# A change to a kernel

A Trainium2 kernel in raw Bass. Each change is traced through the code before it is run; then its result is given, and at the end why.

## The inputs

From the reference program:

~~~python
D_MODEL = 1024
BATCH = 1
SEQ = 256
DEPTH = 2
D_MIX = D_MODEL
HG_HEADS = 4
HG_DK = 64
HG_DV = 64
HG_QK = HG_HEADS * HG_DK
HG_W = HG_HEADS * HG_DV
GD_HEADS = 4
GD_DK = 128
GD_DV = 128
GD_QK = GD_HEADS * GD_DK
GD_W = GD_HEADS * GD_DV
RG_W = D_MIX - HG_W - GD_W
RG_BLOCKS = 4
RG_BD = RG_W // RG_BLOCKS
RG_C = 8.0
CONV_W = 4
D_FF = 2816
CHUNK = 64
EPS = 1e-6
SPLIT_SIZES = (HG_QK, HG_QK, HG_W, HG_W, GD_QK, GD_QK, GD_W, GD_W, GD_HEADS, GD_HEADS, RG_W, RG_W)
SPLIT_POINTS = tuple(int(p) for p in np.cumsum(SPLIT_SIZES)[:-1])
N_IN = int(sum(SPLIT_SIZES))
DEPTH_2 = 1
PLE_DIM = 256
RET_HEADS = 4
RET_QK_DIM = 256
RET_V_DIM = 512
RET_CHUNK = 128
RET_ROPE_BASE = 10000.0
DIL_GROUPS = ((128, 1), (512, 4), (2048, 16))
DIL_SLOTS = 8
DIL_HEAD_DIM = 64
DIL_BLOCK = 128
ROPE_THETA = 500000.0
ROPE_DIM = DIL_HEAD_DIM // 4
D_FF_2 = 4 * D_MODEL
RET_QK_W = RET_HEADS * RET_QK_DIM
RET_V_W = RET_HEADS * RET_V_DIM
DIL_HEADS = len(DIL_GROUPS) * DIL_SLOTS
def setup_inputs(seed=0):
    out = dict(first_inputs(seed))
    for name, value in second_inputs(seed + 1).items():
        if name != "x":
            out[name + "_2"] = value
    return out
def setup_inputs(seed=0):
    import zlib
    import numpy as np
    out = dict(_drawn_inputs(seed))
    spreads = {}
    factors = {'hg_norm_w': 4.696,
     'gd_norm_w': 3.373,
     'rg_br': 6.645,
     'rg_bi': 4.56,
     'norm_ffn2': 3.65,
     'b_gate_2': 8.0,
     'g_post_mix_2': 4.082,
     'g_pre_mlp_2': 12.963,
     'g_post_mlp_2': 19.656,
     'g_pre_ple_2': 33.549,
     'b_ple_gate_2': 64.0,
     'g_post_ple_2': 25.806}
    for name, (base, spread) in spreads.items():
        noise = np.random.default_rng([zlib.crc32(name.encode()), seed]).standard_normal(out[name].shape)
        drawn = base * np.exp(spread * noise) if base else spread * noise
        out[name] = jnp.asarray(drawn.astype(out[name].dtype))
    for name, factor in factors.items():
        out[name] = (out[name] * factor).astype(out[name].dtype)
    return out
~~~

## The kernel

This version passes the check below. Parts that the changes do not touch are left out, as marked.

~~~python
from contextlib import ExitStack
import numpy as np
import concourse.bass as bass
from concourse import mybir
ALU = mybir.AluOpType
ACT = mybir.ActivationFunctionType
AX = mybir.AxisListType
F32 = mybir.dt.float32
F32R = mybir.dt.float32r
I32 = mybir.dt.int32
P = 128
T = 256
NT = T // P
D = 1024
KD = D // P
# ... lines 16 to 18 left out
PANEL = KD * PC
# ... lines 20 to 23 left out
HP = P // 2
# ... lines 25 to 27 left out
DIL_G, DIL_S, DIL_D = 3, 8, 64
DIL_HALF = DIL_D // 4 // 2
RAW_SLOTS, SPLIT_SLOTS, OP_SLOTS = 3, 2, 4
AHEAD = ("gd_ss", "spread", "rg_scan", "hg_prep")
EARLY = 2
# ... lines 33 to 89 left out
def build(nc, ap, out, stop_at=None):
    ctx = ExitStack()
    with ctx:
# ... lines 93 to 95 left out
        def sem(name):
            if name not in sems:
                sems[name] = ctx.enter_context(nc.semaphore(name))
            return sems[name]
        raw = sb("raw", [P, RAW_SLOTS, PANEL])
        w_hi = sb("w_hi", [P, SPLIT_SLOTS, PANEL], F32R)
        w_lo = sb("w_lo", [P, SPLIT_SLOTS, PANEL], F32R)
        u_hi = sb("u_hi", [P, KD, T], F32R)
        u_lo = sb("u_lo", [P, KD, T], F32R)
        op_hi = sb("op_hi", [P, OP_SLOTS, 2 * T], F32R)
        op_lo = sb("op_lo", [P, OP_SLOTS, 2 * T], F32R)
        x = sb("x", [P, KD, T])
        u32 = sb("u32", [P, KD, T])
        sq = sb("sq", [P, KD, T])
# ... lines 110 to 112 left out
        cols = sb("cols", [P, NCOL])
# ... lines 114 to 120 left out
        acc = ctx.enter_context(nc.psum_tensor("acc", [P, KD * T], F32))
# ... lines 122 to 127 left out
        def c(name, i=0, n=1, rows=P):
            o = COL_AT[name] + i
            return cols[0:rows, o:o + n]
# ... lines 131 to 135 left out
        def view(at, *shape):
            n = int(np.prod(shape))
            v = arena[:, at:at + n]
# ... lines 139 to 182 left out
        halves = [slice(0, HP), slice(HP, P)]
        def gained_chunk(t, n_ops, b):
            return t[:, (n_ops + b) % OP_SLOTS, :].rearrange("p (a t) -> p a t", t=T)
# ... lines 186 to 204 left out
        ya = view(13568, KD, T)
# ... lines 206 to 209 left out
        sga = view(0, KD, T)
        yb = view(2048, KD, T)
        gate_t = view(2048, KD, T)
# ... lines 213 to 218 left out
        schedule, panels, ops = [], [], []
        bank_users = []
        n_col = n_act = n_dve = n_row = 0
        count = {"norm": 0, "fill": 0, "x": 0, "normed": 0, "group": 0}
# ... lines 223 to 225 left out
        def panel(src, kt, ncols, kind, xop, ready, **more):
            nonlocal n_col, n_act, n_dve, n_row
            r = dict(p=len(panels), src=src, kt=kt, nc=ncols, kind=kind, xop=xop, ready=ready, **more)
            if kind != "row" and early[0]:
                n_scaled[0] += 1
                r.update(xop=g_op(early[1]["ops"]), ready=[], gained=count["fill"] if early[0] == EARLY else None, scaled=n_scaled[0],
                         norm=count["norm"], fill=early[1], half=EARLY - early[0])
# ... lines 233 to 245 left out
            panels.append(r)
            schedule.append(("panel", r))
            return r
        def wide(w, c0, ready, dst):
            nonlocal n_col, n_act
            for half in range(2):
                get = (lambda kk, half=half: u_op(4 * half + kk))
                r = dict(p=len(panels), src=w[:, 4 * half:4 * half + 4, c0:c0 + 2 * PC], kt=KD // 2, nc=2 * PC, kind="W",
                         xop=get, ready=ready, half=half, c=n_col, by="act", dst=dst)
                panels.append(r)
                schedule.append(("panel", r))
            for m in range(NT):
                n_act += 1
                bank_users.append(("act", n_act))
                n_col += 1
            r["n"] = n_act
            return r
        def step(name, **more):
            schedule.append((name, dict(panel=len(panels), nx=count["x"], op=len(ops), **more)))
        def g_op(n_ops):
            def get(kk):
                return tuple(gained_chunk(t, n_ops, kk // 2)[:, kk % 2, :] for t in (op_hi, op_lo))
            return get
        def u_op(kk):
            return u_hi[:, kk, :], u_lo[:, kk, :]
        def fill(**more):
            count["fill"] += 1
# ... lines 273 to 285 stand in the diff
            count["x"] += 1
            step("x_update", kind=kind, group=count["group"], **more)
            if kind in ("half", "whole"):
                acc_reader[0] = ("x_updated", 4 * count["x"])
            if kind == "post":
                count["normed"] += 1
                acc_reader[0] = ("acc_normed", count["normed"])
        def operand(src, ready):
            r = dict(r=len(ops), src=src, ready=ready)
            ops.append(r)
            return r
        def op_tiles(r):
            def get(kk):
                s = r["r"] % OP_SLOTS
                return op_hi[:, s, T * kk:T * kk + T], op_lo[:, s, T * kk:T * kk + T]
            return get
        def kpn(w):
            return w.rearrange("(k p) n -> p k n", p=P)
        def row_gemm_panel(w, i, r, first, last, base=None):
            if r is not None:
                ready = [("op_ready", r["r"] + 1)]
                r["panel"] = len(panels)
                get = op_tiles(r)
            else:
                ready = base[0]
                get = (lambda kk, i=i: base[1](2 * i + kk))
            if first and acc_reader[0]:
                ready = ready + [acc_reader[0]]
            panel(kpn(w)[:, 2 * i:2 * i + 2, :], 2, D, "row", get, ready, first=first, last=last)
            if last:
                count["group"] += 1
        def ffn(layer, gain, gate, up, down):
            f = pre_norm(gain, KD * layer)
            n = D_FF // PC
            todo = None
            for i in range(n):
                g = panel(kpn(gate)[:, :, i * PC:(i + 1) * PC], KD, PC, "A", u_op, [("u_ready", 4 * f)],
                          by="act", evac=("silu_h", len(ops)))
                if (layer, i, gain) == (0, 1, "norm_ffn1"):
                    step("setup")
                if (layer, i, gain) == (0, 2, "norm_ffn1"):
                    step("setup_rest")
                if i:
                    step("op_lo", r=todo)
                u = panel(kpn(up)[:, :, i * PC:(i + 1) * PC], KD, PC, "A", u_op, [], by="dve",
# ... lines 331 to 334 left out
                step("op_hi", r=r)
                todo = r
            step("op_lo", r=todo)
            row_gemm_panel(down, n - 1, todo, n == 1, True)
            x_update("half")
        def mixer(l):
            f = pre_norm("norm_mix", KD * l)
            w = kpn(ap["w_in"][l])
            ready = [("u_ready", 4 * f)]
            def cp(c0, n, kind, evac, by="act"):
                return panel(w[:, :, c0:c0 + n], KD, n, kind, u_op, ready, by=by, evac=evac)["n"]
            def y_operand(i, ready):
                r = operand(u32[:, 2 * i:2 * i + 2, :].rearrange("p a b -> p (a b)"), [ready])
                step("op_hi", r=r)
                step("op_lo", r=r)
# ... lines 350 to 409 left out
            x_update("whole")
# ... lines 411 to 420 left out
        def second_block():
            n = norm_sum("x")
            x_update("final", norm=n)
# ... lines 424 to 428 left out
            def cp(c0, kind, evac):
                return panel(w[:, :, c0:c0 + PC], KD, PC, kind, u_op, ready, by="act", evac=evac)["n"]
# ... lines 431 to 447 left out
            for h in range(RET_H):
# ... lines 449 to 456 left out
                for i in range(2):
                    r = operand(ry[h % 2][:, 2 * i:2 * i + 2, :].rearrange("p a b -> p (a b)"), [("ret_y_ready", h + 1)])
                    step("op_hi", r=r)
                    step("op_lo", r=r)
# ... lines 461 to 481 left out
            for i in range(4):
                r = panel(w[:, :, 10752 + i * PC:10752 + (i + 1) * PC], KD, PC, "A", u_op, [], by="act",
# ... lines 484 to 488 left out
            for i in range(2):
                r = operand(u32[:, 2 * i:2 * i + 2, :].rearrange("p a b -> p (a b)"), [("dil_ot", i + 1)])
                step("op_hi", r=r)
                step("op_lo", r=r)
# ... lines 493 to 499 left out
            for i in range(4):
                e = cp(11776 + i * PC, "A", ("gate_bias", sga[:, 2 * i:2 * i + 2, :], "b_gate_2", KD + 2 * i, None))
                step("mixed", i=i, evac=e, dil_op=rs_dil)
                r = operand(u32[:, 2 * i:2 * i + 2, :].rearrange("p a b -> p (a b)"), [("mixed_ready", i + 1)])
                step("op_hi", r=r)
                step("op_lo", r=r)
# ... lines 506 to 508 left out
            n = norm_sum("acc")
            x_update("post", norm=n, gain="g_post_mix_2")
# ... lines 511 to 515 left out
            for i in range(16):
                panel(kpn(ap["w_up_2"][0])[:, :, i * PC:(i + 1) * PC], KD, PC, "A", u_op,
                      [("u_ready", 4 * f)], by="act", evac=("relu", len(ops)))
                step("relu2", r=len(ops), evac=n_act)
                if i == 1:
                    step("op_hi", r=todo)
                    step("op_lo", r=todo)
                if i:
                    row_gemm_panel(ap["w_down_2"][0], i - 1, todo, i == 1, False)
                r = operand(hid[:, len(ops) % 2, :], [("hid_ready", i + 1)] + [("panel_used", len(panels) + 1)] * (i == 0))
                todo = r
                if i:
                    step("op_hi", r=r)
                    step("op_lo", r=r)
            row_gemm_panel(ap["w_down_2"][0], 15, todo, False, True)
            p_op = operand(p32.rearrange("p a b -> p (a b)"), [("p_loaded", 16)])
            step("op_hi", r=p_op)
            step("op_lo", r=p_op)
            n = norm_sum("acc")
            x_update("post", norm=n, gain="g_post_mlp_2")
# ... lines 536 to 539 left out
            for i in range(4):
                e = panel(kpn(ap["w_ple_gate_2"][0])[:, :, i * PC:(i + 1) * PC], KD, PC, "A", u_op,
# ... lines 542 to 544 left out
            n = norm_sum("gated")
            x_update("post_gated", norm=n, gain="g_post_ple_2")
        if stop_at in (None, "first", "mix2", "mlp2"):
            second_block()
        for i, (what, r) in enumerate(schedule):
            if what == "x_update":
                r["gained"] = next((w for w, _ in schedule[i + 1:] if w in ("gained", "norm_sum")), None) == "gained"
        n_x, n_panels = count["x"], len(panels)
        def split_view(t, r):
            return t[:, r["p"] % SPLIT_SLOTS, 0:r["kt"] * r["nc"]]
# ... lines 555 to 557 left out
        def bank_done(eng, r, b):
            if b < 3:
                eng.wait_ge(sem("acc_bank"), 3 * (r["group"] - 1) + b + 1)
# ... lines 561 to 570 left out
        def angles(eng, link, ang, turns, o, part, shift_turns, shift):
# ... lines 572 to 575 left out
            link(ts(turns, turns, magic, None, ALU.subtract))
# ... lines 577 to 587 left out
        def _(sp):
            for b in range(4):
                sp.dma_start(x[:, 2 * b:2 * b + 2, :], ap["x_t"][:, 2 * b:2 * b + 2, :]).then_inc(sem(f"x_loaded{b}"), 16)
                if b == 0:
                    sp.dma_start(cols[:, :], ap["columns"]).then_inc(sem("cols_loaded"), 16)
            for what, r in schedule:
                if what == "panel":
                    p = r["p"]
                    if p == RAW_SLOTS:
                        sp.dma_start(cst[:, :], ap["constants"]).then_inc(sem("cst_loaded"), 16)
                        sp.dma_start(rg_w[:, :], ap["rg_w"]).then_inc(sem("rg_w_loaded"), 16)
                    if p >= RAW_SLOTS:
                        sp.wait_ge(sem("w_hi_ready"), p - RAW_SLOTS + 1)
                        sp.wait_ge(sem("w_lo_ready"), p - RAW_SLOTS + 1)
                    dst = raw[:, p % RAW_SLOTS, 0:r["kt"] * r["nc"]].rearrange("p (k n) -> p k n", k=r["kt"])
                    sp.dma_start(dst, r["src"]).then_inc(sem(f"raw_loaded{p % RAW_SLOTS}"), 16)
# ... lines 604 to 607 left out
        def _(pool):
# ... lines 609 to 641 left out
            def rope(r):
# ... lines 643 to 646 left out
                for i in range(2):
# ... lines 648 to 653 left out
                    tt(x1, x1, b, ALU.subtract)
# ... lines 655 to 675 left out
        def _(pe):
            def mm(o, a, b, start=True, stop=True):
                return pe.matmul(o, a, b, start=start, stop=stop, skip_group_check=True)
            def gemm(r):
# ... lines 680 to 683 left out
                u_ready = dict(r["ready"]).get("u_ready")
                if r["kind"] not in ("row", "W") and r["c"] >= 3:
                    col_bank_free(pe, r["c"] - 3)
                pe.wait_ge(sem("w_hi_ready"), p + 1)
                pe.wait_ge(sem("w_lo_ready"), p + 1)
                wh = split_view(w_hi, r).rearrange("p (k n) -> p k n", k=r["kt"])
                wl = split_view(w_lo, r).rearrange("p (k n) -> p k n", k=r["kt"])
                if r["kind"] == "row":
                    order = [(kk, m) for kk in range(r["kt"]) for m in range(KD)]
                    if r["last"]:
                        order = [(kk, m) for b in range(4) for kk in range(r["kt"]) for m in (2 * b, 2 * b + 1)]
                    for kk, m in order:
                        xh, xl = r["xop"](kk)
                        o = acc[:, T * m:T * m + T]
                        m_ = slice(P * m, P * m + P)
# ... lines 699 to 701 left out
                        if r["last"] and kk == r["kt"] - 1 and m % 2 and m < KD - 1:
                            last.then_inc(sem("acc_bank"), 1)
                elif r["kind"] == "W":
                    for m in range(NT):
# ... lines 706 to 708 left out
                        m_ = slice(P * m, P * m + P)
# ... lines 710 to 716 left out
                else:
                    for m in range(max(r["nc"] // P, 1)):
                        o = colb[:, r["c"] % 3, T * m:T * m + T]
                        for kk in range(r["kt"]):
                            xh, xl = r["xop"](kk)
                            if m == 0 and kk % 2 == 0 and r.get("gained"):
                                pe.wait_ge(sem("gained"), 4 * (r["gained"] - 1) + kk // 2 + 1)
                            if m == 0 and kk % 2 == 0 and u_ready:
                                pe.wait_ge(sem("u_ready"), u_ready - 3 + kk // 2)
                            m_ = slice(P * m, P * m + P)
# ... lines 727 to 732 left out
                            if m == 0 and kk % 2 and r.get("gained"):
                                sums(r["norm"], kk // 2)
                last.then_inc(sem("panel_used"), 1)
            def sums(n, b):
# ... lines 737 to 739 left out
                for kk in (2 * b, 2 * b + 1):
                    last = mm(aux[:, 0:T], ones, sq[:, kk, :], kk == 0, kk == KD - 1)
                if b == 3:
                    last.then_inc(sem("norm_summed"), 1)
            def norm_sum(r):
                if r["next"] != "fill":
                    for b in range(4):
                        sums(r["n"], b)
# ... lines 748 to 783 left out
            def gd_x0(r):
                l = r["l"]
                for j in range(NT):
                    pe.wait_ge(sem("gd_x"), 2 * l + j + 1)
                    for h in range(GD_H):
                        for b in halves:
                            at = slice(HP * h, HP * h + HP)
                            last = mm(bank[j][b, at], xx[b, j, 1, at], ident[b, b])
                    last.then_inc(sem("gd_x0"), 1)
            def gd_y(r):
                l, i = r["l"], r["i"]
                for j in range(NT):
                    pe.wait_ge(sem("gd_xx"), 12 * l + 2 * (i - 1) + j + 1)
                    for h in range(GD_H):
                        at = slice(HP * h, HP * h + HP)
                        if i < 6:
                            for b in halves:
                                last = mm(bank[2 + j][b, at], ltc[b, j, at], xx[b, j, 0, at])
                        else:
                            last = mm(bank[2 + j][halves[1], at], lto[halves[0], j, at], xx[halves[0], j, 0, at])
                    last.then_inc(sem("gd_y"), 1)
            def gd_z(r):
                l, i = r["l"], r["i"]
                for j in range(NT):
# ... lines 808 to 812 left out
                    for h in range(GD_H):
                        at, at2 = slice(HP * h, HP * h + HP), slice(HP * (4 + h), HP * (5 + h))
                        if i < 6:
                            for b in halves:
                                mm(bank[j][b, at], xx[b, j, 1, at], yl[b, j, at])
                            for b in halves:
                                last = mm(bank[j][b, at2], yl[b, j, at], xx[b, j, 1, at])
                        else:
                            last = mm(bank[2 + j][halves[0], at2], yl[halves[1], j, at],
                                      xt[halves[1], j, P * h + HP:P * h + P])
                    last.then_inc(sem("gd_z"), 1)
            def hg_level(r):
# ... lines 825 to 837 left out
                for i in range(4 if n else 0):
                    ch, at, o = i // 2, P * (i % 2), slice(HP * i, HP * i + HP)
                    for s in range(1 if n == 1 else 2):
                        for par in range(2):
                            if n < 8:
                                e = de[halves[par], n % 4, T * ch + at + HP * s:T * ch + at + HP * s + HP]
                                a = q = e
                                if n == 1:
                                    q = de[halves[par], n % 4, T * ch + at + HP:T * ch + at + P]
                            else:
                                a, q = (v[halves[par], ch, at + HP * s:at + HP * s + HP] for v in (hk, hq))
# ... lines 849 to 871 left out
            def gd_chunks(r):
                l = r["l"]
                hs = [slice(P * h, P * h + P) for h in range(GD_H)]
# ... lines 875 to 905 left out
            def ret_scores(r):
# ... lines 907 to 910 left out
                for s0, n, at in ((0, T, 0), (P, P, T)):
                    for i in range(2):
                        last = mm(aux[:, at:at + n], rqk[:, 8 + 2 * h + i, s0:s0 + P], rqk[:, 2 * h + i, s0:T], i == 0, i == 1)
                last.then_inc(sem("ret_scores"), 1)
            def ret_values(r):
# ... lines 916 to 920 left out
                for i in range(4):
                    o = colb[:, i // 2, T * (i % 2):T * (i % 2) + T]
                    e = slice(RET_V * h + P * i, RET_V * h + P * i + P)
# ... lines 924 to 944 left out
            def dil(r):
# ... lines 946 to 948 left out
                def scores(i):
# ... lines 950 to 952 left out
                    for j, g, at, n, _ in dil_units[u]:
                        t = 4 * g + pair
                        for par in range(2):
                            last = mm(dil_banks[i % 2][par][:, at:at + n], qt[halves[par], t, P * j:P * j + P],
                                      kt_[halves[par], t, 0:n])
                    last.then_inc(sem("dil_scores"), 1)
                def turn(a):
# ... lines 960 to 962 left out
                    for g in range(DIL_G):
                        for b, at in enumerate((P * g, 3 * P + T * g, 3 * P + T * g + P)):
                            i = 3 * g + b
                            last = pe.transpose(colb[:, i // 4, P * (i % 4):P * (i % 4) + P], ds_[a % 4][:, at:at + P], ident)
                    last.then_inc(sem("dil_p_turned"), 1)
                def values(a):
# ... lines 969 to 971 left out
                    for j in range(NT):
                        at = 2 * DIL_D * (a % 4) + DIL_D * j
                        for g in range(DIL_G):
                            v = slice(64 * (8 * g + a), 64 * (8 * g + a) + 64)
                            for s in range(j + 1):
                                pt = dp[:, P * (3 * g + j + s):P * (3 * g + j + s + 1)]
                                for b in halves:
                                    last = mm(bank[3][b, at:at + DIL_D], pt[:, b], av[:, s, v],
# ... lines 980 to 991 left out
                        if i < n_units:
                            scores(i)
                    values(2 * p + 1)
            def dil_end(r):
                pe.wait_ge(sem("dil_o"), 2)
                for t in range(4):
                    for j in range(NT):
                        last = pe.transpose(acc[:, T * t + P * j:T * t + P * j + P], do[:, j, P * t:P * t + P], ident)
                last.then_inc(sem("dil_o_turned"), 1)
            run = {"panel": gemm, "norm_sum": norm_sum, "gd_ss": gd_ss, "rg_gates": rg_gates,
                   "spread": spread, "gd_scores": gd_scores, "gd_x0": gd_x0, "gd_y": gd_y, "gd_z": gd_z,
                   "hg_level": hg_level, "hg_out": hg_out, "gd_chunks": gd_chunks, "gd_norm": gd_norm, "ret_scores": ret_scores,
                   "ret_values": ret_values, "ret_norm": ret_norm, "dil_turn": dil_turn, "dil": dil,
                   "dil_end": dil_end}
            for what, r in schedule:
                if what in run:
                    run[what](r)
        @block.scalar
        def _(act):
            chain = [0]
            def link(ins):
                chain[0] += 1
                ins.then_inc(sem("act_chain"), 1)
                act.wait_ge(sem("act_chain"), chain[0])
            def split_hi(r):
                p = r["p"]
# ... lines 1018 to 1030 stand in the diff
            def split_hi_to(p):
                while n_hi[0] <= min(p, n_panels - 1):
                    split_hi(panels[n_hi[0]])
                    n_hi[0] += 1
            def act_t_free(n):
                if n >= 2:
                    name, v = ops[n - 2]["ready"][0]
                    act.wait_ge(sem(name), v)
            n_wide = [0]
            def wide_out(r):
                if r["half"] == 0:
                    return
                n_wide[0] += 1
                if r.get("tok", 0) >= 2:
                    act.wait_ge(sem("dil_turned"), 2 * r["tok"] - 2)
                for m in range(NT):
                    if m == 0:
                        act.wait_ge(sem("wide_first"), n_wide[0])
                    else:
                        act.wait_ge(sem("panel_used"), r["p"] + 1)
                    act.activation(r["dst"][:, m, :], colb[:, (r["c"] + m) % 3, :], ACT.Copy).then_inc(sem("act_evac"), 1)
            def panel(r):
                split_hi_to(r["p"] + 1)
                if r.get("scaled"):
                    fill(r["fill"], r["half"])
                    split_hi_to(r["p"] + 2)
                if r["kind"] == "W":
# ... lines 1058 to 1061 left out
                if r.get("scaled"):
                    act.wait_ge(sem("scaled"), r["scaled"])
# ... lines 1064 to 1070 left out
                    ins = act.activation(act_t[:, what[1] % 2, :], src, ACT.Silu)
                elif what[0] == "relu":
                    act_t_free(what[1])
                    ins = act.activation(act_t[:, what[1] % 2, :], src, ACT.Relu)
                elif what[0] == "tap":
                    act.activation(what[1], src2, ACT.Copy)
                    for t in range(2):
                        ins = act.activation(what[2][:, t, :], src2[:, t, :], ACT.Copy, scale=c("gd_conv_w", what[3] + t))
                elif what[0] == "gate_bias":
                    if what[4] is not None and what[4] >= 2:
                        act.wait_ge(sem("ya_gated"), what[4] - 1)
                    for m in range(2):
                        dst = what[1] if len(what[1].shape) == 3 else what[1].rearrange("p (a b) -> p a b", b=T)
                        ins = act.activation(dst[:, m, :], src2[:, m, :], ACT.Sigmoid, bias=c(what[2], what[3] + m))
                else:
                    fn = {"copy": ACT.Copy, "gelu": ACT.Gelu_apprx_tanh, "sigmoid": ACT.Sigmoid, "silu": ACT.Silu}[what[0]]
                    ins = act.activation(what[1], src2, fn)
                ins.then_inc(sem("act_evac"), 1)
            def ln_exp_tables():
                act.preload_act_table_set("natural_log_exp_and_others")
            def rstd_from(o, s, scale, b2=0.0):
                link(act.activation(o, s, ACT.Ln, bias=bias_eps, scale=scale))
                return act.activation(o, o, ACT.Exp, scale=-0.5, bias=b2)
            def norm_sum(r):
                for b in range(4):
                    s = slice(2 * b, 2 * b + 2)
# ... lines 1097 to 1102 stand in the diff
                    elif r["src"] == "acc":
                        bank_done(act, r, b)
                        src = bank[b].rearrange("p (a t) -> p a t", t=T)
                    else:
                        act.wait_ge(sem("gated_ready"), b + 1)
                        src = gate_t[:, s, :]
# ... lines 1109 to 1115 stand in the diff
                ln_exp_tables()
                act.wait_ge(sem("norm_summed"), r["n"])
                rstd_from(rstd[:, :], aux[:, 0:T], 1.0 / D).then_inc(sem("rstd_ready"), 1)
            def fill(r, half):
                for i in (2 * half, 2 * half + 1):
                    act.wait_ge(sem("u32_ready"), 4 * (r["n"] - 1) + i + 1)
                    act.activation(u_hi[:, 2 * i:2 * i + 2, :], u32[:, 2 * i:2 * i + 2, :], ACT.Copy)\
                        .then_inc(sem("u_hi_ready"), 1)
            def op_hi_(r):
                r = r["r"]
                for name, v in r["ready"]:
                    act.wait_ge(sem(name), v)
                if r["r"] >= OP_SLOTS:
                    act.wait_ge(sem("panel_used"), ops[r["r"] - OP_SLOTS]["panel"] + 1)
                src = r["src"]
                if isinstance(src, tuple):
                    src = u32[:, 2 * src[1]:2 * src[1] + 2, :].rearrange("p a b -> p (a b)")
                act.activation(op_hi[:, r["r"] % OP_SLOTS, :], src, ACT.Copy).then_inc(sem("op_hi_ready"), 1)
            def setup(r):
                act.wait_ge(sem("setup_a"), 1)
                act.activation(small[0:8, 34:36], c("a_log_rows", 0, 2, 8), ACT.Exp)
                act.activation(small[:, 36:40], small[:, 36:40], ACT.Exp, scale=-1.0)
                act.activation(small[:, 112:116], small[:, 112:116], ACT.Exp).then_inc(sem("setup_e"), 1)
            def gate_rows(r):
                l = r["l"]
                act.wait_ge(sem("gates_z"), l + 1)
                act.activation(gt[1], gt[0], ACT.Sigmoid).then_inc(sem("gates_sig"), 1)
                link(act.activation(gt[3], gt[2], ACT.Abs))
                act.activation(gt[4], gt[3], ACT.Exp, scale=-1.0).then_inc(sem("gates_e"), 1)
            def gd_conv(r):
                l, i = r["l"], r["i"]
                act.wait_ge(sem("gd_conv"), 2 * (6 * l + i + 1))
                s = slice(2 * i, 2 * i + 2)
# ... lines 1149 to 1152 left out
            def gd_ss(r):
# ... lines 1154 to 1159 left out
                act.activation(flat[:, 0:1024], flat[:, 0:1024], ACT.Exp, scale=-0.5, bias=bias_lndk)
                act.activation(flat[:, 1024:2048], flat[:, 1024:2048], ACT.Exp, scale=-0.5).then_inc(sem("gd_rn"), 1)
            def rg_gates(r):
# ... lines 1163 to 1170 left out
                for t in range(2):
                    ins = act.activation(rt[:, t, :], r_ig[:, t, :], ACT.Tanh, scale=sp4[:, 2 * l + t:2 * l + t + 1])
                ins.then_inc(sem("rg_tanh"), 1)
            def rg_scan(r):
# ... lines 1175 to 1177 left out
                act.activation(rsq, rsq, ACT.Exp, scale=0.5).then_inc(sem("rg_root"), 1)
# ... lines 1179 to 1195 left out
            def gd_reset(l, j):
                yl4 = yl[:, j, :].rearrange("p (h t) -> p h t", t=HP)
                act.activation(yl4, bc(k("half_ident", 0, HP), 1, 4), ACT.Copy).then_inc(sem("gd_reset"), 1)
            def gd_x0(r):
                l = r["l"]
                for j in range(NT):
                    act.wait_ge(sem("gd_x0"), 2 * l + j + 1)
                    act.activation(xx[:, j, 0, :], bank[j][:, 0:4 * HP], ACT.Copy).then_inc(sem("gd_xx"), 1)
                for j in range(NT):
                    gd_reset(l, j)
            def gd_y(r):
                l, i = r["l"], r["i"]
                if i == 6:
                    b = halves[1]
                    for j in range(NT):
                        act.wait_ge(sem("gd_y"), 12 * l + 10 + j + 1)
                        act.activation(yl[b, j, :], bank[2 + j][b, 0:4 * HP], ACT.Copy).then_inc(sem("gd_y64"), 1)
            def gd_z(r):
                l, i = r["l"], r["i"]
                for j in range(NT):
# ... lines 1216 to 1218 left out
                    lo, hi = halves
                    if i < 5:
                        act.activation(xx[:, j, :, :].rearrange("p a b -> p (a b)"), bank[j], ACT.Copy).then_inc(sem("gd_xx"), 1)
                        gd_reset(l, j)
                    elif i == 5:
                        act.activation(xx[lo, j, 0, :], bank[j][lo, 0:4 * HP], ACT.Copy).then_inc(sem("gd_xx"), 1)
                        act.activation(x4[hi, :, HP:P], z4[hi], ACT.Copy).then_inc(sem("gd_xt_diag"), 1)
                        act.activation(x4[lo, :, 0:HP], z4[lo], ACT.Copy)
                    else:
                        act.activation(x4[lo, :, HP:P], z4[lo], ACT.Copy).then_inc(sem("gd_solved"), 1)
            def hg_out(r):
                l = r["l"]
                act.wait_ge(sem("hg_copied"), 9 * l + 9)
                lo = halves[0]
                act.activation(hat[lo].rearrange("p a b t -> p (a b) t")[:, :, 0:HP], hatc[lo].rearrange("p a b t -> p (a b) t"),
                               ACT.Copy).then_inc(sem("hg_turned"), 1)
                act.wait_ge(sem("hg_o"), l + 1)
                link(act.activation(ho, tail(l)[0].rearrange("p (a b) -> p a b", b=T), ACT.Copy))
                act.activation(sq[:, 0:2, :], ho, ACT.Square).then_inc(sem("hg_sq"), 1)
                for n in range(3):
                    act.wait_ge(sem("gd_turned"), 3 * l + n + 1)
                    dst = vtok[:, n, :] if n < 2 else ktok.rearrange("p a b -> p (a b)")
                    act.activation(dst, aux[:, :], ACT.Copy).then_inc(sem("gd_tok"), 1)
            def gd_chunks(r):
# ... lines 1243 to 1246 left out
                act.activation(st.rearrange("p a b -> p (a b)"), tail(l)[0], ACT.Copy).then_inc(sem("gd_state_copied"), 1)
            def gd_norm(r):
                l = r["l"]
                for i in range(2):
                    s = slice(2 * i, 2 * i + 2)
# ... lines 1252 to 1263 left out
            def ret_values(r):
# ... lines 1265 to 1270 left out
                link(act.activation(ry[h % 2].rearrange("p a b -> p (a b)"), colb[:, 0:2, :].rearrange("p a b -> p (a b)"), ACT.Copy))
# ... lines 1272 to 1281 left out
            def dil_turn(r):
# ... lines 1283 to 1285 left out
                act.activation(dst, aux[:, :].rearrange("p (a b) -> p a b", b=T), ACT.Copy).then_inc(sem("dil_turn_copied"), 1)
            def dil(r):
                def weights(a):
                    act.wait_ge(sem("dil_max"), a + 1)
                    d = ds_[a % 4]
                    for j in range(NT):
                        at, n = (0, 3 * P) if j == 0 else (3 * P, 6 * P)
                        ins = act.activation(d[:, at:at + n], d[:, at:at + n], ACT.Exp,
# ... lines 1294 to 1296 left out
                def turned(a):
# ... lines 1298 to 1300 left out
                    act.activation(dp, colb[:, :, :].rearrange("p a b -> p (a b)")[:, 0:9 * P], ACT.Copy)\
                        .then_inc(sem("dil_pt"), 1)
                for p in range(DIL_S // 2):
                    weights(2 * p)
                    weights(2 * p + 1)
                    turned(2 * p)
                    turned(2 * p + 1)
            run = {"panel": panel, "norm_sum": norm_sum, "op_hi": op_hi_, "setup": setup, "gate_rows": gate_rows,
                   "gd_conv": gd_conv, "gd_ss": gd_ss, "rg_gates": rg_gates, "rg_scan": rg_scan, "spread": spread,
                   "hg_prep": hg_prep, "hg_exponents": hg_exponents, "gd_x0": gd_x0, "gd_y": gd_y, "gd_z": gd_z, "hg_out": hg_out,
                   "gd_chunks": gd_chunks, "gd_norm": gd_norm, "ret_sines": ret_sines, "ret_values": ret_values,
                   "ret_norm": ret_norm, "dil_sines": dil_sines, "dil_turn": dil_turn, "dil": dil}
            for what, r in schedule:
                if what in AHEAD + ("gate_rows", "gd_conv", "rg_gates", "gd_chunks"):
                    split_hi_to(r["panel"] + 1)
                if what in run:
                    run[what](r)
        @block.vector
        def _(dve):
            chain = [0]
            def link(ins):
                chain[0] += 1
                ins.then_inc(sem("dve_chain"), 1)
                dve.wait_ge(sem("dve_chain"), chain[0])
            normed = [0]
            tt, ts, stt = dve.tensor_tensor, dve.tensor_scalar, dve.scalar_tensor_tensor
# ... lines 1327 to 1344 stand in the diff
                split_lo_to(r["p"] + 1)
                if r.get("scaled"):
                    fill(r["fill"], r["half"])
                if r["kind"] in ("row", "W"):
                    return
                src = colb[:, r["c"] % 3, :]
                if r.get("scaled"):
                    dve.wait_ge(sem("rstd_ready"), r["norm"])
                if r.get("scaled") or r["by"] == "dve":
                    dve.wait_ge(sem("panel_used"), r["p"] + 1)
                if r.get("scaled"):
                    s = src[:, 0:T * max(r["nc"] // P, 1)].rearrange("p (a t) -> p a t", t=T)
                    tt(s, s, bc(rstd[:, :], 1, r["nc"] // P), ALU.mult).then_inc(sem("scaled"), 1)
                    split_lo_to(r["p"] + 2)
                if r["by"] != "dve":
                    return
                if r.get("scaled"):
                    dve.wait_ge(sem("scaled"), r["scaled"])
                what = r["evac"]
                if what[0] == "h":
                    n = what[1]
                    dve.wait_ge(sem("act_evac"), what[2])
                    if n >= 2:
                        dve.wait_ge(sem("op_hi_ready"), n - 1)
                        dve.wait_ge(sem("op_ready"), n - 1)
                    tt(hid[:, n % 2, :], act_t[:, n % 2, :], src, ALU.mult).then_inc(sem("dve_evac"), 1)
                else:
                    dve.tensor_copy(what[1], src[0:what[3], 0:T]).then_inc(sem("dve_evac"), 1)
                    dve.wait_ge(sem("dve_evac"), r["n"])
            def relu2(r):
                dve.wait_ge(sem("act_evac"), r["evac"])
                n = r["r"]
                dve.wait_ge(sem("op_hi_ready"), n - 1)
                dve.wait_ge(sem("op_ready"), n - 1)
                tt(hid[:, n % 2, :], act_t[:, n % 2, :], act_t[:, n % 2, :], ALU.mult).then_inc(sem("hid_ready"), 1)
            def op_lo_(r):
                r = r["r"]
                dve.wait_ge(sem("op_hi_ready"), r["r"] + 1)
                src = r["src"]
                if isinstance(src, tuple):
                    src = u32[:, 2 * src[1]:2 * src[1] + 2, :].rearrange("p a b -> p (a b)")
                s = r["r"] % OP_SLOTS
# ... lines 1387 to 1405 stand in the diff
                for i in range(2 * half, 2 * half + 3):
                    if i < 2 * half + 2:
                        s = slice(2 * i, 2 * i + 2)
                        for kk in (2 * i, 2 * i + 1):
                            ins = stt(u32[:, kk, :], x[:, kk, :], c(r["gain"], r["at"] + kk), rstd[:, :], ALU.mult, ALU.mult)
                        ins.then_inc(sem("u32_ready"), 1)
                    if i > 2 * half:
                        dve.wait_ge(sem("u_hi_ready"), 4 * (r["n"] - 1) + i)
                        s = slice(2 * i - 2, 2 * i)
                        tt(u_lo[:, s, :], u32[:, s, :], u_hi[:, s, :].bitcast(F32), ALU.subtract).then_inc(sem("u_ready"), 1)
            update = [None]
            def x_update(r):
                def chunk(b):
                    s = slice(2 * b, 2 * b + 2)
                    if r["kind"] in ("half", "whole"):
                        bank_done(dve, r, b)
                        ins = stt(x[:, s, :], bank[b].rearrange("p (a t) -> p a t", t=T),
                                  0.5 if r["kind"] == "half" else 1.0, x[:, s, :], ALU.mult, ALU.add)
                    elif r["kind"] == "final":
                        for i in (2 * b, 2 * b + 1):
                            ins = stt(x[:, i, :], x[:, i, :], c("norm_final", i), rstd[:, :], ALU.mult, ALU.mult)
                    else:
                        ins = tt(x[:, s, :], x[:, s, :], u32[:, s, :], ALU.add)
                    ins.then_inc(sem("x_updated"), 1)
                    dve.wait_ge(sem("x_updated"), 4 * (r["nx"] - 1) + b + 1)
                if r["kind"] not in ("half", "whole"):
                    dve.wait_ge(sem("rstd_ready"), r["norm"])
                if r["kind"] in ("post", "post_gated"):
                    for i in range(KD):
                        src = acc[:, T * i:T * i + T] if r["kind"] == "post" else gate_t[:, i, :]
                        ins = stt(u32[:, i, :], src, c(r["gain"], i), rstd[:, :], ALU.mult, ALU.mult)
# ... lines 1437 to 1443 left out
                if not r["gained"]:
                    for b in range(4):
                        chunk(b)
            def setup(r):
# ... lines 1448 to 1452 left out
                tt(small[:, 112:114], lb[:, 0:2], small[:, 116:118], ALU.subtract)
                tt(small[:, 114:116], lb[:, 2:4], small[:, 116:118], ALU.subtract).then_inc(sem("setup_a"), 1)
            def setup_rest(r):
# ... lines 1456 to 1470 left out
                link(tt(lbv[:, 2:4], e1, e0, ALU.subtract))
# ... lines 1472 to 1482 left out
            def gate_cum(r):
# ... lines 1484 to 1487 left out
                link(stt(g[5], g[2], 0.0, g[5], ALU.max, ALU.add))
                link(ts(g[5], g[5], neg_a[:, l:l + 1], None, ALU.mult))
                for j in range(NT):
                    s = slice(P * j, P * j + P)
# ... lines 1492 to 1494 left out
                stt(gates_c[:, :], g[1], k("sel_beta", 0, 1, 8), g[7], ALU.mult, ALU.add).then_inc(sem("gates_ready"), 1)
            def spread(r):
# ... lines 1497 to 1500 left out
                for j in range(NT):
                    for h in range(GD_H):
                        ins = stt(dt_[:, j, P * h:P * h + P], acc[:, 1024 + T * h + P * j:1024 + T * h + P * j + P],
                                  gcol[:, 8 * j + 4 + h:8 * j + 5 + h], k("neg", 0, P), ALU.subtract, ALU.add)
                ins.then_inc(sem("gates_diff"), 1)
            def conv(done, dst, src, w, taps, b=None):
                for n, tap in enumerate(taps):
                    for t in range(2):
                        if n or b is None:
                            if n:
                                dve.wait_ge(sem("dve_chain"), chain[0] - (n < len(taps) - 1 or t == 0))
                            ins = stt(dst[:, t, :], src[:, t, tap:tap + T], w(tap, t), dst[:, t, :], ALU.mult, ALU.add)
# ... lines 1513 to 1546 left out
            def gd_scores(r):
# ... lines 1548 to 1553 left out
                for j in range(NT):
# ... lines 1555 to 1560 left out
                    lo, hi = halves
                    for dst, src in ((c4[lo], (lo, slice(0, 4), lo)), (c4[hi], (hi, slice(0, 4), hi)), (o4[lo], (lo, slice(0, 4), hi))):
                        ins = stt(dst, l4[src], -1.0, rb[src], ALU.mult, ALU.mult)
# ... lines 1564 to 1566 left out
                    dve.memset(xt[hi, j, :].rearrange("p (h t) -> p h t", t=P)[:, :, 0:HP], 0.0)
# ... lines 1568 to 1593 left out
            def hg_exponents(r):
# ... lines 1595 to 1601 left out
                tt(dv[:, :, 1, :], cv[:, :, 1, :], mid, ALU.subtract)
                tt(dv[:, :, 0, :], mid, cv[:, :, 0, :], ALU.subtract).then_inc(sem("hg_de"), 1)
# ... lines 1604 to 1640 left out
            def gd_chunks(r):
# ... lines 1642 to 1653 left out
                for t in range(2):
                    ins = stt(u32[:, t, :], ho[:, t, :], c("hg_norm_w", l), hrs[:, T * t:T * t + T], ALU.mult, ALU.mult)
# ... lines 1656 to 1659 left out
                link(tt(tmp, v4[1], tmp, ALU.subtract))
# ... lines 1661 to 1663 left out
            def gd_out(r):
                l = r["l"]
                for i in range(2):
                    s = slice(2 * i, 2 * i + 2)
# ... lines 1668 to 1671 left out
                    link(stt(y, tail(l)[(2, 0)[i]].rearrange("p (a t) -> p a t", t=T), c("gd_norm_w", l), grs[:, s, :],
# ... lines 1673 to 1691 left out
            def dil_rope(r):
# ... lines 1693 to 1695 left out
                for j in range(NT):
# ... lines 1697 to 1706 left out
                    tt(x1, x1, b, ALU.subtract)
                    ins = tt(x2, x2, a, ALU.add)
                ins.then_inc(sem("dil_roped"), 1)
            def dil(r):
                dve.wait_ge(sem("dmask_loaded"), 16)
                def outputs(q):
                    s = slice(8 * q, 8 * q + 8)
# ... lines 1714 to 1721 left out
                for p in range(DIL_S // 2):
                    for u in range(3):
                        i = 3 * p + u
                        dve.wait_ge(sem("dil_scores"), i + 1)
                        for par in range(2):
                            if p >= 2 and u == 0:
                                dve.wait_ge(sem("dil_p_turned"), 2 * (p - 2) + par + 1)
                            n, at = sum(v[3] for v in dil_units[u]), dil_units[u][0][4]
                            ins = stt(ds_[2 * (p % 2) + par][:, at:at + n], dil_banks[i % 2][par][:, 0:n], DIL_D ** -0.5,
                                      dmask[:, at:at + n], ALU.mult, ALU.add)
# ... lines 1732 to 1756 left out
            def mixed(r):
                i = r["i"]
                s = slice(2 * i, 2 * i + 2)
# ... lines 1760 to 1773 left out
            run = {"panel": panel, "op_lo": op_lo_, "gained": gained, "x_update": x_update, "gate_rows": gate_rows,
# ... lines 1775 to 1784 left out
            dve.wait_ge(sem("cols_loaded"), 16)
            for what, r in schedule:
                if what in AHEAD:
                    split_lo_to(r["panel"] + 1)
                if what in run:
                    run[what](r)
def kernel(**inputs):
# ... lines 1792 to 1805 left out
    for g, name in enumerate(("rg_wr", "rg_wi")):
        for n in range(4):
            s = slice(64 * (n % 2), 64 * (n % 2) + 64)
# ... lines 1809 to 1811 left out
    data = {
        "x_t": i["x"][0].T.reshape(KD, P, T).transpose(1, 0, 2),
# ... lines 1814 to 1824 left out
    out = nc.dram_tensor("out", (P, KD, T), F32, kind="ExternalOutput").ap()
# ... lines 1826 to 1829 left out
~~~

## The check

Each version is built for the chip and then run in the instruction-level simulator with its race detector on. The run must end, and the outputs must be finite and agree with the reference within bounds. A version can fail by a data race, a semaphore race, a deadlock, NaN or inf, wrong values, a read of memory that it has not written, or a refusal by the build. The simulator fills memory that was never written with NaN and refuses most reads of bytes that still belong to an earlier tile. The race detector takes semaphore waits and drains, with what follows from them, as order. Queue order serves between TensorE's matmuls and transposes, except in the row-tile case below; on another engine it does not order a compute instruction's write after an earlier compute instruction's read, whatever the distance. It also counts as data races, when nothing orders them, two engines on one PSUM bank and 32-partition quadrant, reads included; two matmuls from different row tiles of one tiling mode into one bank and quadrant; and two Pool instructions in which different Q7 cores both read or both write the same 16 partitions, the cores being counted from each operand's start partition. A wait on an engine's compute instruction covers its earlier compute instructions. Most reads of SBUF or PSUM bytes last written under another tensor's name are refused, padding included.

## Change 1, to the kernel above

~~~diff
--- before.py
+++ after.py
@@ -273,13 +273,13 @@
             early[0] = EARLY
             early[1] = dict(n=count["fill"], panel=len(panels), ops=len(ops), **more)
             return count["fill"]
-        def norm_sum(src, next_="x_update"):
+        def norm_sum(src, next_="x_update", **more):
             count["norm"] += 1
-            step("norm_sum", n=count["norm"], src=src, x=count["x"], group=count["group"], next=next_, fill=count["fill"])
+            step("norm_sum", n=count["norm"], src=src, x=count["x"], group=count["group"], next=next_, fill=count["fill"], **more)
             return count["norm"]
         def pre_norm(gain, at):
             step("gained", gain=gain, at=at, n=count["fill"] + 1)
-            n = norm_sum("x", "fill")
+            n = norm_sum("x", "fill", gain=gain, at=at)
             f = fill(norm=n, gain=gain, at=at)
             return f
         def x_update(kind, **more):
@@ -1018,13 +1018,6 @@
                 act.wait_ge(sem(f"raw_loaded{p % RAW_SLOTS}"), 16 * (p // RAW_SLOTS + 1))
                 if p >= SPLIT_SLOTS:
                     act.wait_ge(sem("panel_used"), p - SPLIT_SLOTS + 1)
-                if r.get("scaled"):
-                    for kk in range(KD):
-                        s = slice(kk * r["nc"], (kk + 1) * r["nc"])
-                        ins = act.activation(split_view(w_hi, r)[:, s], raw[:, p % RAW_SLOTS, s], ACT.Copy,
-                                             scale=c(r["fill"]["gain"], r["fill"]["at"] + kk))
-                    ins.then_inc(sem("w_hi_ready"), 1)
-                    return
                 act.activation(split_view(w_hi, r), raw[:, p % RAW_SLOTS, 0:r["kt"] * r["nc"]], ACT.Copy)\
                     .then_inc(sem("w_hi_ready"), 1)
             n_hi = [0]
@@ -1097,6 +1090,7 @@
                     if r["src"] == "x":
                         if r["x"] == 0:
                             act.wait_ge(sem(f"x_loaded{b}"), 16)
+                            act.wait_ge(sem("cols_loaded"), 16)
                         if r["x"]:
                             act.wait_ge(sem("x_updated"), 4 * (r["x"] - 1) + b + 1)
                         src = x[:, s, :]
@@ -1109,7 +1103,10 @@
                     if r["src"] == "x" and r["next"] == "fill":
                         if b == 3:
                             act.wait_ge(sem("panel_used"), r["panel"])
-                        act.activation(gained_chunk(op_hi, r["op"], b), src, ACT.Copy).then_inc(sem("g_hi_ready"), 1)
+                        for t in range(2):
+                            ins = act.activation(gained_chunk(op_hi, r["op"], b)[:, t, :], x[:, 2 * b + t, :], ACT.Copy,
+                                                 scale=c(r["gain"], r["at"] + 2 * b + t))
+                        ins.then_inc(sem("g_hi_ready"), 1)
                     act.activation(sq[:, s, :], src, ACT.Square).then_inc(sem("sq_ready"), 1)
                 if r["next"] == "fill":
                     split_hi_to(r["panel"] + (r["n"] > 1))
@@ -1327,18 +1324,11 @@
             def split_lo(r):
                 p = r["p"]
                 dve.wait_ge(sem("w_hi_ready"), p + 1)
-                if r.get("scaled"):
-                    for kk in range(KD):
-                        s = slice(kk * r["nc"], (kk + 1) * r["nc"])
-                        ins = stt(split_view(w_lo, r)[:, s], raw[:, p % RAW_SLOTS, s], c(r["fill"]["gain"], r["fill"]["at"] + kk),
-                                  split_view(w_hi, r)[:, s].bitcast(F32), ALU.mult, ALU.subtract)
-                    ins.then_inc(sem("w_lo_ready"), 1)
-                    return
                 tt(split_view(w_lo, r), raw[:, p % RAW_SLOTS, 0:r["kt"] * r["nc"]],
                    split_view(w_hi, r).bitcast(F32), ALU.subtract).then_inc(sem("w_lo_ready"), 1)
             n_lo = [0]
             def split_lo_to(p):
-                while n_lo[0] <= min(p, n_panels - 1):
+                while n_lo[0] <= min(p, n_panels - 1) and not panels[n_lo[0]].get("gained"):
                     split_lo(panels[n_lo[0]])
                     n_lo[0] += 1
             def panel(r):
@@ -1387,19 +1377,23 @@
                 tt(op_lo[:, s, :], src, op_hi[:, s, :].bitcast(F32), ALU.subtract).then_inc(sem("op_ready"), 1)
             def g_lo_(r, b):
                 dve.wait_ge(sem("g_hi_ready"), 4 * (r["n"] - 1) + b + 1)
-                s = slice(2 * b, 2 * b + 2)
-                tt(gained_chunk(op_lo, r["op"], b), x[:, s, :], gained_chunk(op_hi, r["op"], b).bitcast(F32), ALU.subtract).then_inc(sem("gained"), 1)
+                hi, lo = gained_chunk(op_hi, r["op"], b), gained_chunk(op_lo, r["op"], b)
+                for t in range(2):
+                    ins = stt(lo[:, t, :], x[:, 2 * b + t, :], c(r["gain"], r["at"] + 2 * b + t), hi[:, t, :].bitcast(F32),
+                              ALU.mult, ALU.subtract)
+                ins.then_inc(sem("gained"), 1)
             def gained(r):
                 for b in range(4):
                     if r["nx"] == 0:
                         dve.wait_ge(sem(f"x_loaded{b}"), 16)
                     else:
                         update[0](b)
+                    if b == (0 if r["nx"] else 3):
+                        split_lo(panels[n_lo[0]])
+                        n_lo[0] += 1
                     if b:
                         g_lo_(r, b - 1)
                 g_lo_(r, 3)
-                if r["nx"] == 0:
-                    split_lo_to(0)
             def fill(r, half):
                 dve.wait_ge(sem("rstd_ready"), r["norm"])
                 dve.wait_ge(sem("panel_used"), r["panel"])
~~~

### Trace

1. Hunks in order.
 - `norm_sum` and `pre_norm` carry `gain` and `at` into the schedule entry.
 - `split_hi` loses its scaled branch (`w_hi`, `w_hi_ready`).
 - ACT `norm_sum` gains a wait on `cols_loaded`.
 - The ACT write to `op_hi` chunks becomes two activations scaled by `cols`.
 - `split_lo` loses its scaled branch, and `split_lo_to` now stops before a panel with `gained` set.
 - `g_lo_` becomes two `stt` into `op_lo`.
 - `gained` itself splits one panel, at b=0 (or b=3 when `nx` is 0), and the tail `split_lo_to(0)` goes.

2. Are the new keys present where they are read? `step("norm_sum", ..., **more)` receives `gain` and `at`, which clash with no key among `panel, nx, op, n, src, x, group, next, fill`. They are read only under `r["src"] == "x" and r["next"] == "fill"`. `pre_norm` is the only printed caller that passes "fill"; `norm_sum("x")` in `second_block`, `"acc"` and `"gated"` never reach that branch. Some second-block lines around pre-norm are left out and cannot be checked.

3. Values. Before, w·gain met x; now w meets x·gain. ACT writes hi = rounded(gain·x) for kk = 2b+t, with column `r["at"] + 2 * b + t`. DVE writes gain·x − hi with the same index. `g_op` reads `gained_chunk(t, n_ops, kk // 2)[:, kk % 2, :]`, so kk=5 reads b=2, t=1: the column is at+5, as it must be.
 Do both early panels agree? Panel p has `gained` equal to the fill count; panel p+1 has `gained=None` but the same `xop`, and its `scaled` is one higher. Both splits are now plain, and both operands already carry the gain. The later `rstd` multiply is unchanged, and `sq` still squares `src`, the ungained x. The factor appears exactly once in each product.

4. Operands. `gained_chunk(...)[:, t, :]` is [128, 256] fp32r; x[:, kk, :] is [128, 256]; the scalar is [128, 1] from `cols`. All lie in SBUF and start at partition 0. The Trainium skill's hang rule for VectorE concerns two SBUF tensor inputs starting in different quadrants; here both start in quadrant 0. The removed branches used the same activation scale form and the same `stt` form.

5. Who has written `cols` when ACT reads it? On the first pass `r["x"] == 0`, so ACT waits `cols_loaded` at 16 before the first scaled activation. Later passes follow on the same queue. DVE waits `cols_loaded` before its loop. SP issues that DMA after x chunk 0, waiting on nothing, so this wait ends.

6. Does `panels[n_lo[0]]` in `gained` name the right panel? At the start n_lo=0, and panel 0 is the first after `pre_norm`, with gained=1. At b=3, after `x_loaded3`, DVE splits panel 0; n_lo=1. Then `panel(0)` calls `split_lo_to(1)`; panel 1 has `gained` None, so it is split; n_lo=2.
 A middle trip: the last row panel p−1 runs `split_lo_to(p)`, which ends with n_lo=p because panel p is flagged. An `AHEAD` step also halts there. The call happens before the `row`/`W` return, so n_lo cannot lag; the guard means it cannot run past. `gained` then takes p, and `panel(p)` continues with p+1.

7. Could the first `gained` wait for ever? DVE at b=3 waits `w_hi_ready` 1. ACT `norm_sum` for n=1 runs b=0..3 on `x_loaded`, `cols_loaded` and `panel_used` ≥ 0, none from DVE, then `split_hi_to(0)` once `raw_loaded0` is 16. SP sends panels 0 to 2 without a wait. So DVE goes on to `g_lo_(2)` and `g_lo_(3)`, whose `g_hi_ready` values 3 and 4 are already coming. PE panel 0 waits `w_lo_ready` 1, then `gained` 1 to 4. The order closes.

8. The harder case: nx>0, b=0. DVE runs chunk 0, then waits `w_hi_ready` p+1 before chunk 1. ACT in `norm_sum` waits for `x_updated` of chunk 1 and calls `split_hi_to(r["panel"] + 1)` only after its loop. If panel p were split only there, both would stop. But ACT `panel(p-1)` already began with `split_hi_to(r["p"] + 1)`, covering p before `norm_sum`. That split waits `panel_used` p−1, meaning panels through p−2, whose halves DVE supplied earlier, and raw slot p, for which SP needs `w_lo_ready` p−2. All precede `gained`, so no cycle forms.

9. What if a row panel stood between `pre_norm` and the flagged panel? Then ACT would not yet have split it, and step 8 would turn into a stop. The candidate is `p_op`. It is op n−1, and chunk b=3 goes to slot (n+3)%4, the same slot, once `panel_used` reaches `r["panel"]`. A row panel after `pre_norm` would therefore have read overwritten data already before the change. Its panel must precede `pre_norm`; it is left out here. `wide` panels first would leave `u_ready` without its `fill`, since only scaled panels run it, so they cannot come first either.

10. Does the delayed `w_lo_ready` p+1 starve anyone? SP needs it for raw panel p+3. ACT's `split_hi_to(p+1)` in `norm_sum` needs raw p+1, which needs `w_lo_ready` p−1: already given. PE needs it for panel p, later in its queue. ACT's b=3 wait on `panel_used` p needs panel p−1, whose low half is done, since n_lo=p.

11. Slot hazards. `w_lo` slot p%2 was read by panel p−2. `split_lo` waits `w_hi_ready` p+1, issued after ACT's wait on `panel_used` p−1, so the reader is done. The raw slot is released only by both split semaphores. Each pair of writes to `op_hi` or `op_lo` increments on its second instruction, and a wait on an engine's compute instruction covers its earlier compute instructions, so the counts stay at four per norm. The PE consumer waits `4 * (gained-1) + kk//2 + 1`, unchanged. DVE reads x after its own `x_updated` wait in `chunk`. The waits that guard reuse of the `op_hi` slots are untouched.

12. Weighing. No printed line breaks an order, and the arithmetic is the same product with the gain moved. The riskiest new access is the split of panel p inside `gained` at b=0, between x chunks; it is closed by `split_hi_to(r["p"] + 1)` at the start of ACT's `panel` for p−1. What remains open is an unseen order of second-block panels, where a deadlock would be the form of failure. The forecast is a pass.

Verdict before the run: it passes the check (chance of passing: 88 in 100).

### Result

The version passed the check. It also gave the right result on a Trainium2 chip.

## Why change 1 passed

A near version failed with a data race:

~~~text
RaceCondition: Single-core race (core 0)
READ(cols) without proper synchronization with prior op WRITE(cols) that updates cols_loaded to 16, but this READ only waited on cols_loaded >= 0. The prior op is SDMA packets on HWDGE queue of SP (qSPDynamicHW) engines 0,1,2,3,4,5,6,7,8,9,10,11,12,13,14,15 (#1 on engine 0).
Prior Instruction I-53 :  SP DMACopy out=[dt.float32@cols_set:[[268, 128], [1, 268]]] in=[dt.float32@columns_set:[[268, 128], [1, 268]]] queue=qSPDynamicHW mode=Copy oob_is_err=True cce_op=AluOpType.bypass single_packet=False ant_dge_precooked=True  update:S[cols_loaded]+=16
[cut]
~~~

From that version to this one:

~~~diff
--- before.py
+++ after.py
@@ -1091,4 +1091,5 @@
                         if r["x"] == 0:
                             act.wait_ge(sem(f"x_loaded{b}"), 16)
+                            act.wait_ge(sem("cols_loaded"), 16)
                         if r["x"]:
                             act.wait_ge(sem("x_updated"), 4 * (r["x"] - 1) + b + 1)
~~~

The easiest break is ACT's first read of `cols`. SP issues x chunk 0, then `cols`, then the other x chunks and the panels. The old code first used the gain on ACT in `split_hi`, after `raw_loaded0` reached 16. That DMA was issued later than `cols`, and the Trainium skill's DMA page says a semaphore increment lands only after every earlier write from that SDMA engine. With both transfers on all 16 engines, that wait likely covered `cols`.

The change moves the first gain read to `norm_sum` at b=0, where only `x_loaded0` has been waited for, and that DMA precedes `cols`. From b=1 on, the x wait belongs to a later DMA. `act.wait_ge(sem("cols_loaded"), 16)` closes the gap.

The near version lacks exactly that line. Its message names the `cols` write, I-53, and a read that waited on `cols_loaded >= 0`. The part printed does not name the reader; likely it is the b=0 activation with `scale=c(r["gain"], ...)`. The deciding rule, from the message, is that a read needs a wait covering the DMA that wrote its bytes.

The new `w_hi_ready` wait inside `gained` also ends: on later passes because ACT's `panel` for p−1 starts with `split_hi_to(r["p"] + 1)`, and on the first because ACT's `norm_sum` splits panel 0 after a loop that waits on nothing from DVE. The near version was not run on a chip.

The trace in hindsight. Step 5 decided it: it asked who had written `cols` before ACT reads it, and closed on the added wait; the near version's race confirms that line is needed. It did not note that b=0 is the exposed read. Step 8 closed the other real risk, the split between x chunks, with waits that recount correctly: `panel_used` p−1 and `w_lo_ready` p−2. Steps 2 and 9 leaned on left-out second-block lines, step 9 by inferring the panel order; the pass shows no deadlock from that order.

To carry over. When a change moves a per-column operand to an earlier instruction on an engine, check that the new first read has its own wait on that operand's DMA: the later wait that used to cover it may no longer come first.
